# A change to a kernel

A Trainium2 kernel in raw Bass. Each change is traced through the code before it is run; then its result is given, and at the end why.

## The inputs

From the reference program:

~~~python
D_MODEL = 2048
BATCH = 1
SEQ = 256
DEPTH = 1
D_CONV = 512
N_CONV_GROUPS = 4
D_ATT = 1024
N_HEADS = 8
HEAD_DIM = 128
D_CFM = 512
N_CFM_GROUPS = 4
D_MIX = D_CONV + D_ATT + D_CFM
D_IN = 3 * D_CONV + 3 * D_ATT + 2 * D_CFM
SHORT_CONV_W = 3
CFM_CONV_W = 31
MOBA_BLOCK = 256
MOBA_TOPK = 3
Q_CHUNK = 64
N_GROUPS = 4
EXPERTS_PER_GROUP = 8
N_EXPERTS = N_GROUPS * EXPERTS_PER_GROUP
TOPK_IN_GROUP = 2
D_EXPERT = 512
ROW_BLOCK = 128
EPS = 1e-6
NEG = -1e30
kernel_name = 'hymba_parallel_conv_moba_conformer_hmoe'
_drawn_inputs = setup_inputs
def setup_inputs(seed: int = 0) -> dict:
    key = jax.random.key(seed)
    ks = jax.random.split(key, 20)
    L, D = DEPTH, D_MODEL
    def nrm(k, shape, scale):
        return jax.random.normal(k, shape, jnp.float32) * scale
    return {
        'x': nrm(ks[0], (BATCH, SEQ, D), 1.0),
        'norm1_g': 1.0 + nrm(ks[1], (L, D), 0.01),
        'w_in': nrm(ks[2], (L, D, D_IN), D ** -0.5),
        'conv_a_w': nrm(ks[3], (L, SHORT_CONV_W, D_CONV), SHORT_CONV_W ** -0.5),
        'conv_c_w': nrm(ks[4], (L, CFM_CONV_W, D_CFM), CFM_CONV_W ** -0.5),
        'conv_c_b': nrm(ks[5], (L, D_CFM), 0.01),
        'ln_c_g': 1.0 + nrm(ks[6], (L, D_CFM), 0.01),
        'ln_c_b': nrm(ks[7], (L, D_CFM), 0.01),
        'w_out': nrm(ks[8], (L, D_MIX, D), D_MIX ** -0.5),
        'norm2_g': 1.0 + nrm(ks[9], (L, D), 0.01),
        'router_g_w': nrm(ks[10], (L, D, N_GROUPS), D ** -0.5),
        'router_g_b': nrm(ks[11], (L, N_GROUPS), 0.01),
        'router_e_w': nrm(ks[12], (L, D, N_EXPERTS), D ** -0.5),
        'router_e_b': nrm(ks[13], (L, N_EXPERTS), 0.01),
        'w_gate': nrm(ks[14], (L, N_EXPERTS, D, D_EXPERT), D ** -0.5),
        'w_up': nrm(ks[15], (L, N_EXPERTS, D, D_EXPERT), D ** -0.5),
        'w_down': nrm(ks[16], (L, N_EXPERTS, D_EXPERT, D), D_EXPERT ** -0.5),
        'final_g': 1.0 + nrm(ks[17], (D,), 0.01),
    }
def setup_inputs(seed=0):
    import zlib
    import numpy as np
    out = dict(_drawn_inputs(seed))
    spreads = {}
    factors = {'norm1_g': 2.909,
     'conv_c_b': 3.441,
     'ln_c_g': 14.004,
     'ln_c_b': 49.054,
     'norm2_g': 3.218,
     'router_g_b': 8.883,
     'router_e_b': 19.693,
     'final_g': 180.779}
    for name, (base, spread) in spreads.items():
        noise = np.random.default_rng([zlib.crc32(name.encode()), seed]).standard_normal(out[name].shape)
        drawn = base * np.exp(spread * noise) if base else spread * noise
        out[name] = __import__('jax').numpy.asarray(drawn.astype(out[name].dtype))
    for name, factor in factors.items():
        out[name] = (out[name] * factor).astype(out[name].dtype)
    return out
~~~

## The kernel

This version passes the check below. Parts that the changes do not touch are left out, as marked.

~~~python
from contextlib import ExitStack
import concourse.bass as bass
from concourse import mybir
ALU = mybir.AluOpType
ACT = mybir.ActivationFunctionType
AX = mybir.AxisListType
F32 = mybir.dt.float32
F32R = mybir.dt.float32r
BF16 = mybir.dt.bfloat16
I32 = mybir.dt.int32
U32 = mybir.dt.uint32
P = 128
S = 256
T = S // P
D = 2048
C = D // P
NB = 512
J = NB // P
# ... lines 19 to 23 left out
SLOTS = 2 * S
W_ROWS = 64
OVER = SLOTS // W_ROWS - 1
HD = D // 2
EPS = 1e-6
STAGES = 4
CM = C // STAGES
PARTS = 3
CW = C * NB // STAGES
MASKED = -3.0e33
COL_BG, COL_CG, COL_XV, COL_Q, COL_K, COL_V, COL_A, COL_GATE = 0, 512, 1024, 1536, 2560, 3584, 4608, 5120
FIRST_BLOCKS = [COL_A, COL_GATE, COL_CG, COL_XV, COL_BG]
N_FIRST = len(FIRST_BLOCKS)
N_HALVES = N_HEADS // HALF_HEADS
OUT_BLOCK0 = N_FIRST + 3 * N_HALVES
MOE_BLOCK0 = OUT_BLOCK0 + D // NB
QUARTERS = 4
BLOCKS = D // NB
PIECES = 6
RING = 9
EARLY = 7
FIRST_LOADS = EARLY + 1
LENT_PIECE = 0
TURN = (7, 0, 8, 1, 2, 5, 6, 3, 4)
HALVED = (8, 9, 10, 11, 12, 13, 14)
CROWD_SLOTS = (0, 1, 5, 6, 7, 8)
FINAL_SLOT = 2
ROUND = 3
PIECE = C * NB // 2
# ... lines 53 to 59 stand in the diff
ROUNDS = (E - 1) // ROUND
assert MOE_BLOCK0 % 3 == 0 and PARTS == 3 and C % STAGES == 0
R_WA, R_WC = 0, TAPS_A
R_CB = R_WC + TAPS_C
R_LG, R_LB = R_CB + 1, R_CB + 2
N_PAR = R_LB + 1
def hybrid_moe_program(nc, a, out):
    with ExitStack() as ctx:
        def sb(name, shape, dt=F32):
            return ctx.enter_context(nc.sbuf_tensor(name, shape, dt))
        def sem(name):
            return ctx.enter_context(nc.semaphore(name))
        x_tok = sb("x_tok", [P, T, D])
        with ExitStack() as early:
            bias_d = early.enter_context(nc.sbuf_tensor("bias_d", [P, 3 * P], F32))
            rstdT = early.enter_context(nc.sbuf_tensor("rstdT", [P, S], F32))
            parT = early.enter_context(nc.sbuf_tensor("parT", [P, J, N_PAR], F32))
# ... lines 77 to 84 left out
        with ExitStack() as early:
            h_both = early.enter_context(nc.sbuf_tensor("h_both", [P, C * 2 * S], F32R))
            stage = [early.enter_context(nc.sbuf_tensor(f"stage{m}", [P, CW], F32)) for m in range(STAGES)]
            w_hi = [early.enter_context(nc.sbuf_tensor(f"w_hi{i}", [P, CW], F32R)) for i in range(PARTS)]
            w_lo = [early.enter_context(nc.sbuf_tensor(f"w_lo{i}", [P, CW], F32R)) for i in range(PARTS)]
# ... lines 90 to 98 left out
        assert Z0 + J * ZC - TMP0 >= HALF_HEADS * SOFT
        with ExitStack() as early:
            x_parts = early.enter_context(nc.sbuf_tensor("x_parts", [P, 2 * PIECE], F32R))
        zone_u = sb("zone_u", [P, max(Z0 + J * ZC, 2 * PIECE)])
        def u3(at, a_, b_, pat="p (a b) -> p a b"):
            return zone_u[:, at:at + a_ * b_].rearrange(pat, a=a_)
# ... lines 105 to 110 stand in the diff
        re = zone_u[:, T * D + 2 * NB:T * D + 2 * NB + C * E]
        qT, kT = u3(Q0, HALF_HEADS, S), u3(K0, HALF_HEADS, S)
        v_tok = u3(V0, T, NB)
        cvT, tmpT = u3(CV0, J, S), u3(TMP0, J, S)
        sqT = u3(HC0, J, S)
        hcT, zT = u3(HC0, J, HCW), u3(Z0, J, ZC)
# ... lines 117 to 127 left out
        y_rows = sb("y_rows", [P, HD])
# ... lines 129 to 131 left out
        before = sb("before", [P, P])
        g1 = sb("g1", [P, C])
# ... lines 134 to 143 left out
        sq_parts = sb("sq_parts", [P, T, BLOCKS])
# ... lines 145 to 171 left out
        lent_piece = sorted_rows[:, PIECE:2 * PIECE]
        yT_hi, yT_lo = (z[:, :].rearrange("p (c s) -> p c s", c=C) for z in (y_hi, y_lo))
        def x_of(z, t, c):
            return x_split[:, z, t, c // CM, c % CM, :]
        def x_block(z, t, b):
            return x_split[:, z, t, :, :, b * NB // C:(b + 1) * NB // C]
# ... lines 178 to 184 stand in the diff
        w_loaded = [sem(f"w_loaded{m}") for m in range(STAGES)]
        hi_made = sem("hi_made")
        lo_made = sem("lo_made")
        used = sem("used")
        consts = sem("consts")
        pads = sem("pads")
# ... lines 191 to 212 left out
        sum_sq = sem("sum_sq")
# ... lines 214 to 217 left out
        h_ready = sem("h_ready")
        turned = sem("turned")
        short_tap = sem("short_tap")
        turned_dve = sem("turned_dve")
        turned_act = sem("turned_act")
# ... lines 223 to 260 left out
        last_in = [[sem(f"last_in{e}_{q}") for q in range(QUARTERS)] for e in range(2)]
# ... lines 262 to 285 left out
        SS, MS, RT_, RSTD = col(0, 2), col(2, 2), col(4, 2), col(6, 2)
        NMAX, ESUM, ERCP, MAX = (small[:, 8 * i:8 * i + 8] for i in range(1, 5))
# ... lines 288 to 291 left out
        UPPER = slice(W_ROWS, 2 * W_ROWS)
        FINAL_PARTS = tuple((t, slice(lo, hi)) for t, lo, hi in ((0, 0, D // 2), (0, D // 2, D), (1, 0, D // 2),
# ... lines 294 to 296 left out
        w_in = a["w_in"][0].rearrange("(p c) n -> p c n", c=C)
        w_out = a["w_out"][0].rearrange("(c p) n -> p c n", p=P)
        def chunk(n):
            return n + 1
        def columns(w, c0):
            return [w[:, m * CM:(m + 1) * CM, bass.ds(c0, NB)] for m in range(STAGES)]
        def expert_pieces(e):
            gate, up, down = (a[n][0][bass.ds(e, 1)].rearrange("e (p x) n -> p (e x n)", p=P)
                              for n in ("w_gate", "w_up", "w_down"))
            half = [slice(h * PIECE, (h + 1) * PIECE) for h in range(2)]
            return [w[:, at] for at in half for w in (gate, up)] + [down[:, at] for at in half]
        HALF = (slice(0, PART), slice(PART, PIECE))
        def piece_at(e, k):
            n = PIECES * e + k
            assert n != LENT_PIECE
            if n < FIRST_LOADS:
                return n - (n > LENT_PIECE), 16
            turn, at = divmod(n - FIRST_LOADS, RING)
            slot = TURN[at]
# ... lines 316 to 323 stand in the diff
                if len(src.shape) == 3:
                    dst = dst.rearrange("p (c n) -> p c n", c=CM)
                sp.dma_start(dst, src).then_inc(w_loaded[m], 16)
        def split_hi(act, b, br, m):
            act.wait_ge(w_loaded[m], b * 16 + 16)
            if not (isinstance(b, int) and 4 * b + m < PARTS):
                act.wait_ge(used, chunk(4 * b + (m - PARTS)))
            nc.scalar.activation(w_hi[(br + m) % PARTS][:, :], stage[m][:, :], ACT.Copy).then_inc(hi_made, 1)
        def split_lo(dve, b, br, m):
            i = (br + m) % PARTS
            dve.wait_ge(hi_made, chunk(4 * b + m))
            nc.vector.tensor_tensor(w_lo[i][:, :], stage[m][:, :], w_hi[i][:, :].bitcast(F32),
                                    ALU.subtract).then_inc(lo_made, 1)
        def x_sorted_from(first):
            return sorted_rows[:, bass.ds(first, C * SLOTS)].rearrange("p (c n) -> p c n", c=C)[:, :, 0:W_ROWS]
        SCORE_BANK, TURN_BANK, OUT_BANK = (6, 7, 0, 1), (2, 3, 6, 7), (4, 5, 0, 1)
        SORT_BANK, GROUP = (1, 3, 6, 2, 7, 5), 4
        MEAN_BANK, VAR_BANK, MIXED_BANK = 6, 2, (2, 0)
        BACK_BANK, LAST_BANK, BACK_ORDER = (1, 3, 6, 7), (0, 2, 4, 5), (0, 2, 1, 3)
        IN_BANK, SECOND_BANK, FIRST_BACK = 0, 7, (1, 3, 6, 0)
        block = ctx.enter_context(nc.Block())
# ... lines 345 to 354 stand in the diff
                        sp.dma_start(par[row:row + src.shape[0], :], src).then_inc(par_loaded, 16)
                    sp.dma_start(g2[:, :], a["norm2_g"][0].rearrange("(p c) -> p c", c=C)).then_inc(router_loaded, 16)
                    sp.dma_start(g2r[:, :, :], a["norm2_g"][0].rearrange("(b p j) -> p b j", b=BLOCKS, j=J)).then_inc(router_loaded, 16)
                    sp.dma_start(rg.rearrange("p (b g) -> p b g", b=BLOCKS),
                                 a["router_g_w"][0].rearrange("(b p j) g -> p b (j g)", b=BLOCKS, j=J)).then_inc(router_loaded, 16)
# ... lines 360 to 363 left out
            with sp.Fori(0, N_HALVES) as f:
                for m, c0 in enumerate((COL_Q, COL_K, COL_V)):
                    load(sp, f * 3 + (N_FIRST + m), columns(w_in, f * NB + c0))
            def load_piece(k, src):
                sp.dma_start(ring[k][:, :], src).then_inc(piece_loaded[k], 16)
            gate_first, up_first, gate_last, up_last, down_first, down_last = range(PIECES)
            first = expert_pieces(0)
            for b in range(BLOCKS):
                load(sp, OUT_BLOCK0 + b, columns(w_out, b * NB))
                if b == 1:
                    sp.wait_ge(used, chunk(4 * OUT_BLOCK0 - 1))
                    load_piece(slot_of(0, up_first), first[up_first])
                    load_piece(slot_of(0, gate_last), first[gate_last])
            LAST_OUT = 4 * (MOE_BLOCK0 - 1)
            second, third = expert_pieces(1), expert_pieces(2)
            sp.wait_ge(lo_made, chunk(LAST_OUT + 1))
            load_piece(slot_of(0, up_last), first[up_last])
            sp.wait_ge(lo_made, chunk(LAST_OUT + 3))
            load_piece(slot_of(0, down_first), first[down_first])
            def lend(h):
                sp.dma_start(lent_piece[:, HALF[h]], first[gate_first][:, HALF[h]]).then_inc(lent_loaded[h], 16)
            sp.wait_ge(used, chunk(LAST_OUT + 1))
            lend(0)
            sp.wait_ge(used, chunk(LAST_OUT + 2))
            load_piece(slot_of(0, down_last), first[down_last])
            sp.wait_ge(used, chunk(LAST_OUT + 3))
# ... lines 390 to 397 left out
            def load_next(e, k, slot, src):
                lead = k - RING
                wait_used(e + lead // PIECES, lead % PIECES)
                load_piece(slot, src[k])
            def load_half(e, k, src, h):
                slot, part = slot_of(e, k), HALF[h]
                sp.dma_start(ring[slot][:, part], src[k][:, part]).then_inc(piece_loaded[slot], 16)
            for h in range(2):
                sp.wait_ge(sorted_done, CM * (h + 1))
# ... lines 407 to 410 left out
            for h in range(2):
                sp.wait_ge(sorted_done, CM * (h + 3))
# ... lines 413 to 430 left out
            with sp.Fori(1, ROUNDS) as i:
                for r in range(ROUND):
                    e = i * ROUND + r
                    src = expert_pieces(e)
# ... lines 435 to 437 left out
            def load_by_halves(e, src):
                for first in (gate_first, gate_last):
                    for k in (first, first + 1):
                        wait_used(e + (k - RING) // PIECES, (k - RING) % PIECES)
                    for h in range(2):
                        for k in (first, first + 1):
                            sp.dma_start(ring[slot_of(e, k)][:, HALF[h]], src[k][:, HALF[h]]).then_inc(
                                last_in[e - (E - 2)][first + h], 16)
            src = expert_pieces(E - 2)
# ... lines 447 to 449 left out
            src = expert_pieces(E - 1)
            load_by_halves(E - 1, src)
            wait_used(E - 2, 2)
            for j in range(J):
                k, at = down_first + j // 2, HALF[j % 2]
                sp.dma_start(ring[slot_of(E - 1, k)][:, at], src[k][:, at]).then_inc(last_loaded[j], 16)
# ... lines 456 to 461 left out
            def load_crowd(t, e):
                sp.wait_ge(down_used, J * t)
                for k, src in enumerate(expert_pieces(e)):
                    sp.dma_start(ring[CROWD_SLOTS[k]][:, :], src).then_inc(crowd_loaded[k], 16)
# ... lines 466 to 469 left out
            for i, (t, at) in enumerate(FINAL_PARTS):
                sp.wait_ge(fin_ready, i + 1)
                sp.dma_start(out[t * P:(t + 1) * P, at], x_tok[:, t, at]).then_inc(stored, 16)
            sp.wait_ge(stored, 16 * len(FINAL_PARTS))
        @block.gpsimd
        def _(pool):
            step = [0]
            def link(ins):
                step[0] += 1
                ins.then_inc(pool_step, 1)
                pool.wait_ge(pool_step, step[0])
            pool.memset(warm[:, :], 1.0).then_inc(warm_set, 1)
            pool.memset(ones[:, :], 1.0).then_inc(consts, 1)
            link(pool.memset(ident[:, :], 0.0))
# ... lines 484 to 487 left out
            link(pool.iota(bias_d[:, P:3 * P], pattern=[[1, 2 * P]], base=-P, channel_multiplier=-1,
# ... lines 489 to 493 left out
            link(pool.memset(before[:, :], 1.0))
# ... lines 495 to 498 left out
            link(pool.tensor_copy(before_b[:, :], before[:, :]))
            pool.tensor_tensor(from_b[:, :], ones_b[:, :], before_b[:, :], ALU.subtract).then_inc(consts, 1)
# ... lines 501 to 508 left out
            link(pool.memset(rw[:, :, GROUPS:GW], 0.0))
            pool.wait_ge(router_loaded, ROUTER_LOADS)
            pool.memset(rbias[:, GROUPS:GW], MASKED)
            scale = g2r[:, :, :].rearrange("p b j -> p (b j)").unsqueeze(2)
            pool.tensor_tensor(rw[:, :, 0:GROUPS], rg.rearrange("p (c g) -> p c g", c=C),
                               scale.broadcast_to([P, C, GROUPS]), ALU.mult).then_inc(rw_ready, 1)
            pool.tensor_tensor(rw[:, :, GW:], re.rearrange("p (c g) -> p c g", c=C),
                               scale.broadcast_to([P, C, E]), ALU.mult).then_inc(rw_ready, 1)
# ... lines 517 to 522 left out
        def _(act):
            step = [0]
            def link(ins):
                step[0] += 1
                ins.then_inc(act_step, 1)
                act.wait_ge(act_step, step[0])
            act.wait_ge(warm_set, 1)
# ... lines 530 to 550 stand in the diff
            def split_block(b, br, between):
                split_hi(act, b, br, 0)
                split_hi(act, b, br, 1)
                between()
                split_hi(act, b, br, 2)
                split_hi(act, b, br, 3)
            def nothing():
                pass
            def a_out():
                act.wait_ge(pads, 2)
                act.wait_ge(used, chunk(3))
                for j in range(J):
                    nc.scalar.activation(hcT[:, j, TAPS_C - 1:HCW], bank[j][:, S:], ACT.Copy).then_inc(proj_act, 1)
            def gate_out():
                act.wait_ge(used, chunk(7))
                for j in range(J):
                    nc.scalar.activation(tmpT[:, j, :], bank[4 + j][:, S:], ACT.Copy).then_inc(proj_act, 1)
# ... lines 568 to 570 left out
            def cg_out():
                act.wait_ge(used, chunk(11))
                for j in range(J):
                    nc.scalar.activation(zT[:, j, TAPS_A - 1:ZC], bank[j][:, S:], ACT.Copy).then_inc(proj_act, 1)
            def xv_out():
                act.wait_ge(used, chunk(15))
                for j in range(J):
                    nc.scalar.activation(xvT[:, j, :], bank[4 + j][:, S:], ACT.Copy).then_inc(proj_act, 1)
            for b, out_of_former in enumerate((a_out, gate_out, cg_out, xv_out), 1):
                split_block(b, b % 3, out_of_former)
            for m in range(PARTS):
                split_hi(act, N_FIRST, N_FIRST % 3, m)
            act.wait_ge(used, chunk(19))
            for j in range(J):
                nc.scalar.activation(bgT[:, j, :], bank[j][:, S:], ACT.Copy).then_inc(proj_act, 1)
            for j in range(J):
                act.wait_ge(y_f32, j + 1)
                nc.scalar.activation(yT_hi[:, j, :], tmpT[:, j, :], ACT.Copy).then_inc(y_hi_made, 1)
            for f in range(N_HALVES):
                b0, g = f * 3 + N_FIRST, f * HALF_HEADS
                kb, vb, nb = (N_FIRST + 1) % 3, (N_FIRST + 2) % 3, N_FIRST % 3
                split_hi(act, b0, nb, 3)
                split_hi(act, b0 + 1, kb, 0)
                split_hi(act, b0 + 1, kb, 1)
                act.wait_ge(used, chunk(4 * b0 + 3))
                for j in range(J):
                    nc.scalar.activation(qT[:, j, :], bank[4 + j][:, S:], ACT.Copy, scale=float(P) ** -0.5).then_inc(proj_act, 1)
                split_hi(act, b0 + 1, kb, 2)
                split_hi(act, b0 + 1, kb, 3)
                split_hi(act, b0 + 2, vb, 0)
                split_hi(act, b0 + 2, vb, 1)
                act.wait_ge(used, chunk(4 * b0 + 7))
                for j in range(J):
                    nc.scalar.activation(kT[:, j, :], bank[j][:, S:], ACT.Copy).then_inc(proj_act, 1)
                split_hi(act, b0 + 2, vb, 2)
                if f == N_HALVES - 1:
                    for j in range(J):
                        act.wait_ge(ln_centred, j + 1)
                        nc.scalar.activation(sqT[:, j, :], cvT[:, j, :], ACT.Square).then_inc(ln_square, 1)
                split_hi(act, b0 + 2, vb, 3)
                for h in range(HALF_HEADS):
                    act.wait_ge(neg_max, g + (h + 1))
                    for lo, hi, i in ((0, P, 2 * h), (P, 3 * P, 2 * h + 1)):
                        nc.scalar.activation(logits[:, h, lo:hi], logits[:, h, lo:hi], ACT.Exp, bias=NMAX[:, i:i + 1],
                                             accum_out=ESUM[:, i:i + 1]).then_inc(exps, 1)
# ... lines 616 to 620 left out
                act.wait_ge(used, chunk(4 * b0 + 11))
                for t in range(T):
                    nc.scalar.activation(v_tok[:, t, :], bank[4 + t][:, :], ACT.Copy).then_inc(proj_act, 1)
                for h in range(HALF_HEADS):
                    act.wait_ge(probs_turned, g + (h + 1))
                    nc.scalar.activation(logits[:, h, :], bank[TURN_BANK[h]][:, 0:SOFT], ACT.Copy).then_inc(probsT_ready, 1)
                for h in range(HALF_HEADS):
                    act.wait_ge(att_out, g + (h + 1))
                    nc.scalar.activation(yT_hi[:, bass.ds(g + (J + h), 1), :].rearrange("p a s -> p (a s)"),
                                         bank[OUT_BANK[h]][:, 0:S], ACT.Copy).then_inc(y_hi_made, 1)
                split_hi(act, b0 + 3, nb, 2)
            for j in range(J):
                act.wait_ge(ln_scaled, j + 1)
                nc.scalar.activation(cvT[:, j, :], cvT[:, j, :], ACT.Silu, bias=parT[:, j, R_LB:R_LB + 1],
                                     scale=parT[:, j, R_LG:R_LG + 1]).then_inc(ln_out, 1)
            for j in range(J):
                act.wait_ge(ln_out, j + 1)
                nc.scalar.activation(yT_hi[:, 3 * J + j, :], cvT[:, j, :], ACT.Copy).then_inc(y_hi_made, 1)
            split_hi(act, OUT_BLOCK0, OUT_BLOCK0 % 3, 3)
            nc.scalar.activation(warm[:, :], warm[:, :], ACT.Sqrt)
            def squares(b, t):
# ... lines 642 to 644 left out
                nc.scalar.activation(sq_out[t], x_tok[:, t, b * NB:(b + 1) * NB],
                                     ACT.Square, accum_out=sq_parts[:, t, b:b + 1]).then_inc(sq_made, 1)
            def rows_hi(b, t):
                act.wait_ge(mixed_added, T * b + t + 1)
                nc.scalar.activation(x_block(0, t, b), x_rows(t, b), ACT.Copy).then_inc(x_hi_made, 1)
            def turned_out(b):
                act.wait_ge(x_turned, T * b + 1)
                nc.scalar.activation(xT[:, 0, :], bank[4][:, :], ACT.Copy).then_inc(xT_act, 1)
# ... lines 653 to 659 left out
            def root_of_tile(t):
                act.wait_ge(mean_sq, T + t + 1)
                nc.scalar.activation(RT_[:, t:t + 1], MS[:, t:t + 1], ACT.Sqrt).then_inc(root, 1)
# ... lines 663 to 667 left out
            nc.scalar.activation(xT[:, 1, 0:NB // 2], bank[5][:, 0:NB // 2], ACT.Copy).then_inc(xT_half, 1)
# ... lines 669 to 671 left out
            for t in range(T):
                nc.scalar.activation(gexp[:, t, :], lg[:, t, 0:GW], ACT.Exp, bias=NEG_GM[:, t:t + 1],
                                     accum_out=GSUM[:, t:t + 1]).then_inc(gates_exp, 1)
# ... lines 675 to 677 left out
            def window(t):
                first = act.value_load(start_i[0:1, bass.ds(t, 1)], min_val=0, max_val=SLOTS)
                nc.scalar.activation(win, x_sorted_from(first), ACT.Copy).then_inc(win_ready, 1)
            def silu_rows(t, at=IN_BANK):
                act.wait_ge(root_made, t + 1)
                act.wait_ge(in_used, QUARTERS * t + QUARTERS)
                nc.scalar.activation(silu_g[:, :], bank[at][0:W_ROWS, :], ACT.Silu,
                                     scale=root_row[0:W_ROWS, :]).then_inc(silu_done, 1)
            def turned_rows(t):
# ... lines 687 to 689 left out
                nc.scalar.activation(gatesT[:, :], bank[4][:, 0:T * P], ACT.Copy).then_inc(gatesT_ready, 1)
                act.wait_ge(down_used, J * t + J)
                nc.scalar.activation(y_rows[:, 0:NB], bank[4][:, :], ACT.Copy).then_inc(y_act, 1)
# ... lines 693 to 696 left out
            def sort_out(c):
                act.wait_ge(sorted_done, c + 1)
                nc.scalar.activation(x_sorted[:, c, :], bank[SORT_BANK[c % len(SORT_BANK)]][:, :], ACT.Copy,
                                     scale=g2[:, c:c + 1]).then_inc(sorted_act, 1)
# ... lines 701 to 720 left out
            def final_squares(t, i):
                n = BACK_ORDER[i]
                act.wait_ge(returned, RETURNS * (E - 1) + RETURNS // 2 + t * (D // NB) + i + 1)
                nc.scalar.activation(zone_u[:, (4 * t + n) * NB:(4 * t + n + 1) * NB], x_tok[:, t, n * NB:(n + 1) * NB],
                                     ACT.Square, accum_out=sq_final[:, t, n:n + 1]).then_inc(fin_squared, 1)
            def final_root(t):
                act.wait_ge(fin_ms, t + 1)
                nc.scalar.activation(RT_[:, t:t + 1], MS[:, t:t + 1], ACT.Sqrt).then_inc(fin_root, 1)
# ... lines 729 to 736 left out
        def _(dve):
            step = [0]
            def link(ins):
                step[0] += 1
                ins.then_inc(dve_step, 1)
                dve.wait_ge(dve_step, step[0])
# ... lines 743 to 768 stand in the diff
                for m in range(STAGES):
                    split_lo(dve, b, br, m)
                    if between is not None:
                        between(m)
            def summed(n, j, at, former, scale=1.0):
                dve.wait_ge(proj_act, former + j + 1)
                V.scalar_tensor_tensor(at, bank[4 * (n % 2) + j][:, 0:S], scale, at, ALU.mult, ALU.add).then_inc(proj_sum, 1)
# ... lines 776 to 779 left out
            def gated(m):
# ... lines 781 to 791 left out
                for j in range(J):
                    V.tensor_scalar(cvT[:, j, :], hcT[:, j, 0:S], parT[:, j, R_WC:R_WC + 1],
                                    parT[:, j, R_CB:R_CB + 1], ALU.mult, ALU.add).then_inc(conv_tap, 1)
            def taps(first, last):
                with dve.Fori(first, last) as i:
                    for j in range(J):
                        dve.wait_ge(conv_tap, i * J + (j + 1 - J))
                        V.scalar_tensor_tensor(cvT[:, j, :], hcT[:, j, bass.ds(i, S)], parT[:, j, bass.ds(i + R_WC, 1)],
                                               cvT[:, j, :], ALU.mult, ALU.add).then_inc(conv_tap, 1)
# ... lines 801 to 809 left out
            def xv_out(m):
                if m == 1:
# ... lines 812 to 818 left out
                    for i in range(TAPS_A):
                        for j in range(J):
# ... lines 821 to 823 left out
                            else:
                                dve.wait_ge(short_tap, (i - 1) * J + j + 1)
                                ins = V.scalar_tensor_tensor(tmpT[:, j, :], zT[:, j, i:i + S], w, tmpT[:, j, :],
# ... lines 827 to 837 left out
            for j in range(J):
                dve.wait_ge(y_hi_made, j + 1)
                V.tensor_tensor(yT_lo[:, j, :], tmpT[:, j, :], yT_hi[:, j, :].bitcast(F32), ALU.subtract).then_inc(ya_ready, 1)
# ... lines 841 to 844 left out
            for f in range(N_HALVES):
# ... lines 846 to 878 left out
                if f == N_HALVES - 1:
                    dve.wait_ge(ln_mean, 1)
                    for j in range(J):
                        V.scalar_tensor_tensor(cvT[:, j, :], bank[MEAN_BANK][:, 0:S], -1.0 / NB, cvT[:, j, :], ALU.mult,
                                               ALU.add).then_inc(ln_centred, 1)
# ... lines 884 to 886 left out
                if f == N_HALVES - 1:
                    dve.wait_ge(ln_var, 1)
                    V.tensor_scalar(rstdT[:, :], bank[VAR_BANK][:, 0:S], 1.0 / NB, EPS, ALU.mult, ALU.add).then_inc(ln_eps, 1)
# ... lines 890 to 902 left out
                for h in range(HALF_HEADS):
                    dve.wait_ge(y_hi_made, g + (J + h + 1))
                    at = bass.ds(g + (J + h), 1)
                    V.tensor_tensor(yT_lo[:, at, :].rearrange("p a s -> p (a s)"), bank[OUT_BANK[h]][:, 0:S],
                                    yT_hi[:, at, :].bitcast(F32).rearrange("p a s -> p (a s)"),
                                    ALU.subtract).then_inc(att_copied, 1)
                split_lo(dve, b0 + 3, nb, 2)
            for j in range(J):
                dve.wait_ge(y_hi_made, J + N_HEADS + j + 1)
                V.tensor_tensor(yT_lo[:, 3 * J + j, :], cvT[:, j, :], yT_hi[:, 3 * J + j, :].bitcast(F32),
                                ALU.subtract).then_inc(yc_ready, 1)
            split_lo(dve, OUT_BLOCK0, OUT_BLOCK0 % 3, 3)
            def add_tile(b, t):
                at = x_tok[:, t, b * NB:(b + 1) * NB]
                V.tensor_tensor(at, at, bank[MIXED_BANK[b % 2] + t][:, :], ALU.add).then_inc(mixed_added, 1)
            def add_mixed(b):
                dve.wait_ge(used, chunk(4 * (OUT_BLOCK0 + b) + 3))
# ... lines 920 to 924 left out
            def rows_lo(b, t):
                dve.wait_ge(x_hi_made, T * b + t + 1)
                V.tensor_tensor(x_block(1, t, b), x_rows(t, b), x_block(0, t, b).bitcast(F32),
                                ALU.subtract).then_inc(x_lo_made, 1)
# ... lines 929 to 947 left out
            def mean_of_tile(t):
                after(did(V.tensor_reduce(SS[:, t:t + 1], sq_parts[:, t, :], AX.X, ALU.add)))
                V.tensor_scalar(MS[:, t:t + 1], SS[:, t:t + 1], 1.0 / D, EPS, ALU.mult, ALU.add).then_inc(mean_sq, 1)
            def root_of_tile(t):
                dve.wait_ge(root, T + t + 1)
                V.reciprocal(RSTD[:, t:t + 1], RT_[:, t:t + 1]).then_inc(h_ready, 1)
            def logits_of(t):
                dve.wait_ge(h_ready, T + t + 1)
# ... lines 956 to 983 left out
            dve.wait_ge(used, chunk(4 * (OUT_BLOCK0 + LAST) + 3))
# ... lines 985 to 1026 left out
            V.tensor_tensor(DIFF, emax[:, :, 1], emax[:, :, 0], ALU.subtract).then_inc(gates_in, 1)
            after(chosen)
            for t in range(T):
# ... lines 1030 to 1036 left out
                V.scalar_tensor_tensor(pick[:, t, :], iota_row[:, :], SLOT[:, T + t:T + t + 1],
                                       pick[:, t, :].bitcast(F32), ALU.is_equal, ALU.add).then_inc(pick_ready, 1)
# ... lines 1039 to 1055 left out
            def by_choice(of, values):
                for t in range(T):
                    first, second = values(t)
# ... lines 1059 to 1093 left out
            def made_roots(t):
                dve.wait_ge(gates_turned, t + 1)
                V.tensor_reduce(root_row[:, :], bank[4][:, 0:T * P], AX.X, ALU.add).then_inc(root_made, 1)
            def return_rows(t, h, banks):
                for i, n in enumerate(BACK_ORDER):
                    dve.wait_ge(scattered, RETURNS * t + (4 * h + i + 1))
                    at = x_tok[:, h, n * NB:(n + 1) * NB]
                    V.scalar_tensor_tensor(at, bank[banks[n]][:, :], gate_of[:, h, bass.ds(t, 1)], at, ALU.mult,
                                           ALU.add).then_inc(returned, 1)
# ... lines 1103 to 1113 left out
            def upper_rows(t):
# ... lines 1115 to 1117 left out
                V.tensor_copy(y_rows[:, NB:HD], bank[5][:, :]).then_inc(y_dve, 1)
# ... lines 1119 to 1172 left out
            with dve.If(flag > 0):
                mask, now, kept = crowd_mask[:, :], crowd_now[:, :, :], crowd_kept[:, :]
                for i in range(OVER):
# ... lines 1176 to 1178 left out
                    crowd_link(V.tensor_reduce(kept, now, AX.X, ALU.add))
                    V.tensor_scalar(rank[:, :, E + i], kept, starts[:, E + i:E + i + 1], None, ALU.subtract)
                    crowd_link(V.tensor_tensor(now, gate_of[:, :, 0:E], every, ALU.mult))
                    crowd_link(V.tensor_reduce(gate_of[:, :, E + i], now, AX.X, ALU.add))
                    crowd_link(V.tensor_tensor(now, root_of[:, :, 0:E], every, ALU.mult))
                    crowd_link(V.tensor_reduce(root_of[:, :, E + i], now, AX.X, ALU.add))
# ... lines 1185 to 1192 left out
            def final_mean(t):
                dve.wait_ge(fin_squared, (D // NB) * (t + 1))
                link(V.tensor_reduce(SS[:, t:t + 1], sq_final[:, t, :], AX.X, ALU.add))
                V.tensor_scalar(MS[:, t:t + 1], SS[:, t:t + 1], 1.0 / D, EPS, ALU.mult, ALU.add).then_inc(fin_ms, 1)
            final_mean(0)
            for i, (t, at) in enumerate(FINAL_PARTS):
                if i == 1:
                    final_mean(1)
                if at.start == 0:
                    dve.wait_ge(fin_root, t + 1)
                    link(V.reciprocal(RSTD[:, t:t + 1], RT_[:, t:t + 1]))
                V.scalar_tensor_tensor(x_tok[:, t, at], x_tok[:, t, at], RSTD[:, t:t + 1], final_w[:, at],
                                       ALU.mult, ALU.mult).then_inc(fin_ready, 1)
        @block.tensor
        def _(pe):
            M = nc.tensor
            def keep(n):
                for i in range(n):
                    M.matmul(bank[0][:, 0:P], ones_b[:, :], before_b[:, :], start=True, stop=True)
# ... lines 1212 to 1218 stand in the diff
                    if t == T - 1:
                        ins.then_inc(turned, 1)
            pe.wait_ge(consts, START_CONSTS)
            keep(KEEP_START)
# ... lines 1223 to 1234 stand in the diff
            def parts(b, br, m):
                pe.wait_ge(lo_made, chunk(4 * b + m))
                i = (br + m) % PARTS
                return w_hi[i][:, :], w_lo[i][:, :]
            def products(dst, pairs, start, stop):
# ... lines 1240 to 1245 stand in the diff
                        before_chunk(m)
# ... lines 1247 to 1260 stand in the diff
                    if before_chunk is not None:
                        before_chunk(m)
                    hi, lo = parts(b, br, m)
                    if by_tile is None or m < STAGES - 1:
                        order = [(i, t) for i in range(CM) for t in range(T)]
                    else:
                        order = [(i, t) for t in range(T) for i in range(CM)]
                    for i, t in order:
                        c, at, tt = m * CM + i, slice(i * NB, (i + 1) * NB), slice(t * P, (t + 1) * P)
                        ins = products(banks[t][:, :], ((left_hi[:, c, tt], hi[:, at]), (left_hi[:, c, tt], lo[:, at]),
                                                        (left_lo[:, c, tt], hi[:, at])), c == 0, c == C - 1)
# ... lines 1272 to 1291 stand in the diff
                ps = (N_FIRST + 2 * f) * J
                pe.wait_ge(att_copied, g + 2)
                channels(b0, N_FIRST % 3, bank[4:8])
                pe.wait_ge(att_copied, g + HALF_HEADS)
                pe.wait_ge(proj_sum, N_FIRST * J)
                def convolved_mean(m):
# ... lines 1298 to 1300 left out
                    for j in range(J):
                        pe.wait_ge(conv_tap, (TAPS_C - 1) * J + j + 1)
                        ins = M.matmul(bank[MEAN_BANK][:, 0:S], ones[:, :], cvT[:, j, :], start=(j == 0), stop=(j == J - 1))
                    ins.then_inc(ln_mean, 1)
                channels(b0 + 1, (N_FIRST + 1) % 3, bank[0:4], convolved_mean)
                def all_scores(m):
# ... lines 1307 to 1313 left out
                    for h in range(HALF_HEADS):
                        dst = bank[SCORE_BANK[h]]
                        M.matmul(dst[:, 0:P], qT[:, h, 0:P], kT[:, h, 0:P], start=True, stop=True)
                        M.matmul(dst[:, P:SOFT], qT[:, h, P:S], kT[:, h, :], start=True, stop=True).then_inc(scores, 1)
                    if f == N_HALVES - 1:
                        for j in range(J):
                            pe.wait_ge(ln_square, j + 1)
                            ins = M.matmul(bank[VAR_BANK][:, 0:S], ones[:, :], sqT[:, j, :], start=(j == 0), stop=(j == J - 1))
                        ins.then_inc(ln_var, 1)
                rows(b0 + 2, (N_FIRST + 2) % 3, bank[4:6], hT_hi, hT_lo, all_scores)
                if f == N_HALVES - 1:
                    pe.wait_ge(ln_eps, 1)
                for h in range(HALF_HEADS):
                    pe.wait_ge(probs_ready, g + (h + 1))
                    for i in range(3):
                        ins = M.transpose(bank[TURN_BANK[h]][:, i * P:(i + 1) * P], logits[:, h, i * P:(i + 1) * P], ident[:, :])
                    ins.then_inc(probs_turned, 1)
                pe.wait_ge(proj_act, pa + (2 * J + T))
                for h in range(HALF_HEADS):
                    pe.wait_ge(probsT_ready, g + (h + 1))
                    dst, hd = bank[OUT_BANK[h]], slice(h * P, (h + 1) * P)
                    M.matmul(dst[:, 0:P], v_tok[:, 0, hd], logits[:, h, 0:P], start=True, stop=True)
                    M.matmul(dst[:, P:S], v_tok[:, 0, hd], logits[:, h, P:2 * P], start=True, stop=False)
                    M.matmul(dst[:, P:S], v_tok[:, 1, hd], logits[:, h, 2 * P:SOFT], start=False, stop=True).then_inc(att_out, 1)
# ... lines 1338 to 1346 left out
            def turn_tile(b, t):
                x_j = x_tok[:, t, b * NB:(b + 1) * NB].rearrange("p (k j) -> p j k", j=J)
# ... lines 1349 to 1393 left out
            for t in range(T):
                dst = bank[4 + t][:, 0:E]
# ... lines 1396 to 1430 left out
            def gate_up(t, q, gate, up, rows_of, into=IN_BANK, part=range(C // QUARTERS)):
                half, dst = (q % 2) * PART, bank[into]
# ... lines 1433 to 1495 left out
            def first_expert(q):
                pe.wait_ge(sorted_dve, CM // 2 * (q + 1))
                pe.wait_ge(sorted_act, CM // 2 * (q + 1))
# ... lines 1499 to 1619 left out
~~~

## The check

Each version is built for the chip and then run in the instruction-level simulator with its race detector on. The run must end, and the outputs must be finite and agree with the reference within bounds. A version can fail by a data race, a semaphore race, a deadlock, NaN or inf, wrong values, a read of memory that it has not written, or a refusal by the build. The simulator fills memory that was never written with NaN and refuses most reads of bytes that still belong to an earlier tile.

## Change 1, to the kernel above

~~~diff
--- before.py
+++ after.py
@@ -53,7 +53,7 @@
 PART = PIECE // 2
 HC = C // 2
 KEEP_ROUTE, KEEP_PICK = 20, 24
-KEEP_START, KEEP_ROOT, KEEP_SPLIT = 64, 16, 40
+KEEP_START, KEEP_ROOT, KEEP_SPLIT = 48, 8, 6
 GW = 8
 RW = GW + E
 RETURNS = 2 * BLOCKS
@@ -105,6 +105,7 @@
         hT_hi, hT_lo = (h_both[:, :].rearrange("p (c z s) -> p z c s", c=C, z=2)[:, z] for z in range(2))
         h_tok = u3(0, T, D)
         h_tok_c = zone_u[:, 0:T * D].rearrange("p (t k c) -> p t c k", t=T, c=C)
+        x_tok_c = x_tok[:, :, :].rearrange("p t (k c) -> p t c k", c=C)
         x_split = x_parts[:, :].rearrange("p (q z t c k) -> p z t q c k", q=QUARTERS, z=2, t=T, c=CM)
         par = zone_u[0:N_PAR, T * D:T * D + NB]
         rg = zone_u[:, T * D + NB:T * D + NB + C * GROUPS]
@@ -178,7 +179,12 @@
         def x_rows(t, b):
             return x_tok[:, t, b * NB:(b + 1) * NB].rearrange("p (k q c) -> p q c k", q=QUARTERS, c=CM)
         bank = [ctx.enter_context(nc.psum_tensor(f"bank{i}", [P, NB], F32)) for i in range(8)]
-        x_loaded = [sem(f"x_loaded{t}") for t in range(T)]
+        x_loaded = [[sem(f"x_loaded{t}_{h}") for h in range(2)] for t in range(T)]
+        w_early = sem("w_early")
+        first_hi = sem("first_hi")
+        first_lo = sem("first_lo")
+        rstd_made = sem("rstd_made")
+        h_quarter = [sem(f"h_quarter{q}") for q in range(2)]
         par_loaded = sem("par_loaded")
         g1_loaded = sem("g1_loaded")
         router_loaded = sem("router_loaded")
@@ -316,8 +322,8 @@
             return slot, 16 * (turn + 1 + (slot < EARLY) + sum(m <= n and TURN[m - FIRST_LOADS] == slot for m in HALVED))
         def slot_of(e, k):
             return piece_at(e, k)[0]
-        def load(sp, b, chunks):
-            for m, src in enumerate(chunks):
+        def load(sp, b, chunks, first=0):
+            for m, src in list(enumerate(chunks))[first:]:
                 if not (isinstance(b, int) and b == 0):
                     sp.wait_ge(lo_made, chunk(4 * b + (m - 4)))
                 dst = stage[m][:, :]
@@ -345,10 +351,16 @@
         @block.sync
         def _(sp):
             for t in range(T):
-                sp.dma_start(x_tok[:, t, :], a["x"][0, t * P:(t + 1) * P, :]).then_inc(x_loaded[t], 16)
+                for h in range(2):
+                    at = slice(h * HD, (h + 1) * HD)
+                    sp.dma_start(x_tok[:, t, at], a["x"][0, t * P:(t + 1) * P, at]).then_inc(x_loaded[t][h], 16)
             sp.dma_start(g1[:, :], a["norm1_g"][0].rearrange("(p c) -> p c", c=C)).then_inc(g1_loaded, 16)
+            chunks = columns(w_in, FIRST_BLOCKS[0])
+            for c in range(0, CM, 2):
+                sp.dma_start(stage[0][:, c * NB:(c + 2) * NB].rearrange("p (c n) -> p c n", c=2),
+                             chunks[0][:, c:c + 2, :]).then_inc(w_loaded[0] if c else w_early, 16)
             for n, c0 in enumerate(FIRST_BLOCKS):
-                load(sp, n, columns(w_in, c0))
+                load(sp, n, columns(w_in, c0), 0 if n else 1)
                 if n == 0:
                     for row, src in ((R_WA, a["conv_a_w"][0]), (R_WC, a["conv_c_w"][0]), (R_CB, a["conv_c_b"]),
                                      (R_LG, a["ln_c_g"]), (R_LB, a["ln_c_b"])):
@@ -530,21 +542,35 @@
             nc.scalar.activation(warm[:, :], warm[:, :], ACT.Sqrt).then_inc(warm_set, 1)
             act.wait_ge(warm_set, 2)
             for t in range(T):
-                act.wait_ge(x_loaded[t], 16)
-                nc.scalar.activation(h_tok[:, t, :], x_tok[:, t, :], ACT.Square, accum_out=SS[:, t:t + 1]).then_inc(sum_sq, 1)
+                for h in range(2):
+                    at = slice(h * HD, (h + 1) * HD)
+                    act.wait_ge(x_loaded[t][h], 16)
+                    nc.scalar.activation(h_tok[:, t, at], x_tok[:, t, at], ACT.Square,
+                                         accum_out=sq_parts[:, t, h:h + 1]).then_inc(sum_sq, 1)
                 act.wait_ge(mean_sq, t + 1)
                 nc.scalar.activation(RT_[:, t:t + 1], MS[:, t:t + 1], ACT.Sqrt).then_inc(root, 1)
-            split_hi(act, 0, 0, 0)
-            act.wait_ge(g1_loaded, 16)
+            def first_chunk_hi(c):
+                at = slice(c * NB, (c + 1) * NB)
+                nc.scalar.activation(w_hi[0][:, at], stage[0][:, at], ACT.Copy).then_inc(first_hi, 1)
             def turned_hi(ks):
                 for k in ks:
                     act.wait_ge(turned, k + 1)
                     for i in range(2):
-                        ins = nc.scalar.activation(hT_hi[:, 2 * k + i, :], bank[4 + k % 4][:, i * S:(i + 1) * S], ACT.Copy,
-                                                   scale=g1[:, 2 * k + i:2 * k + i + 1])
-                    ins.then_inc(turned_act, 1)
-            turned_hi(range(4))
+                        nc.scalar.activation(hT_hi[:, 2 * k + i, :], bank[4 + k % 4][:, i * S:(i + 1) * S], ACT.Copy,
+                                             scale=g1[:, 2 * k + i:2 * k + i + 1]).then_inc(turned_act, 1)
+            act.wait_ge(w_early, 16)
+            first_chunk_hi(0)
+            act.wait_ge(rstd_made, 1)
+            nc.scalar.activation(h_tok_c[:, T - 1, CM:2 * CM, :], x_tok_c[:, T - 1, CM:2 * CM, :], ACT.Copy,
+                                 scale=RSTD[:, T - 1:T]).then_inc(h_quarter[1], 1)
+            act.wait_ge(g1_loaded, 16)
+            turned_hi(range(1))
+            first_chunk_hi(1)
+            act.wait_ge(w_loaded[0], 16)
+            nc.scalar.activation(w_hi[0][:, 2 * NB:], stage[0][:, 2 * NB:], ACT.Copy).then_inc(hi_made, 1)
+            turned_hi(range(1, 2))
             split_hi(act, 0, 0, 1)
+            turned_hi(range(2, 4))
             split_hi(act, 0, 0, 2)
             turned_hi(range(4, C // 2))
             split_hi(act, 0, 0, 3)
@@ -743,26 +769,42 @@
             V = nc.vector
             dve.sem_inc(att_copied, HALF_HEADS)
             for t in range(T):
-                dve.wait_ge(sum_sq, t + 1)
+                dve.wait_ge(sum_sq, 2 * t + 2)
+                link(V.tensor_tensor(SS[:, t:t + 1], sq_parts[:, t, 0:1], sq_parts[:, t, 1:2], ALU.add))
                 V.tensor_scalar(MS[:, t:t + 1], SS[:, t:t + 1], 1.0 / D, EPS, ALU.mult, ALU.add).then_inc(mean_sq, 1)
                 dve.wait_ge(root, t + 1)
-                link(V.reciprocal(RSTD[:, t:t + 1], RT_[:, t:t + 1]))
-                V.tensor_scalar(h_tok[:, t, :], x_tok[:, t, :], RSTD[:, t:t + 1], None, ALU.mult).then_inc(h_ready, 1)
-            split_lo(dve, 0, 0, 0)
+                if t == 0:
+                    link(V.reciprocal(RSTD[:, t:t + 1], RT_[:, t:t + 1]))
+                    V.tensor_scalar(h_tok[:, t, :], x_tok[:, t, :], RSTD[:, t:t + 1], None, ALU.mult).then_inc(h_ready, 1)
+            def scaled(cs):
+                return V.tensor_scalar(h_tok_c[:, T - 1, cs, :], x_tok_c[:, T - 1, cs, :], RSTD[:, T - 1:T], None, ALU.mult)
+            def first_chunk_lo(c):
+                at = slice(c * NB, (c + 1) * NB)
+                dve.wait_ge(first_hi, c + 1)
+                V.tensor_tensor(w_lo[0][:, at], stage[0][:, at], w_hi[0][:, at].bitcast(F32), ALU.subtract).then_inc(first_lo, 1)
+            def turned_lo(cs):
+                for c in cs:
+                    dve.wait_ge(turned_act, c + 1)
+                    at = (c % 2) * S
+                    V.scalar_tensor_tensor(hT_lo[:, c, :], bank[4 + c // 2 % 4][:, at:at + S], g1[:, c:c + 1],
+                                           hT_hi[:, c, :].bitcast(F32), ALU.mult, ALU.subtract).then_inc(turned_dve, 1)
+            V.reciprocal(RSTD[:, T - 1:T], RT_[:, T - 1:T]).then_inc(rstd_made, 1)
+            dve.wait_ge(rstd_made, 1)
+            scaled(slice(0, CM)).then_inc(h_quarter[0], 1)
+            first_chunk_lo(0)
             dve.wait_ge(g1_loaded, 16)
-            def turned_lo(ks):
-                for k in ks:
-                    dve.wait_ge(turned_act, k + 1)
-                    for i in range(2):
-                        c = 2 * k + i
-                        ins = V.scalar_tensor_tensor(hT_lo[:, c, :], bank[4 + k % 4][:, i * S:(i + 1) * S], g1[:, c:c + 1],
-                                                     hT_hi[:, c, :].bitcast(F32), ALU.mult, ALU.subtract)
-                    ins.then_inc(turned_dve, 1)
-            turned_lo(range(4))
+            turned_lo(range(2))
+            first_chunk_lo(1)
+            dve.wait_ge(hi_made, 1)
+            V.tensor_tensor(w_lo[0][:, 2 * NB:], stage[0][:, 2 * NB:], w_hi[0][:, 2 * NB:].bitcast(F32),
+                            ALU.subtract).then_inc(lo_made, 1)
+            turned_lo(range(2, CM))
+            scaled(slice(2 * CM, C)).then_inc(h_ready, 1)
             split_lo(dve, 0, 0, 1)
-            turned_lo(range(4, C // 2))
-            for m in range(2, STAGES):
-                split_lo(dve, 0, 0, m)
+            turned_lo(range(CM, 2 * CM))
+            split_lo(dve, 0, 0, 2)
+            turned_lo(range(2 * CM, C))
+            split_lo(dve, 0, 0, 3)
             dve.wait_ge(par_turned, 1)
             V.tensor_copy(parT[:, :, :], bank[7][:, 0:J * N_PAR].rearrange("p (j n) -> p j n", j=J)).then_inc(par_ready, 1)
             def split_block(b, br, between=None):
@@ -1212,7 +1254,7 @@
             def turn(ks, t):
                 for k in ks:
                     if k >= 4:
-                        pe.wait_ge(turned_dve, k - 3)
+                        pe.wait_ge(turned_dve, 2 * (k - 3))
                     for i in range(2):
                         ins = M.transpose(bank[4 + k % 4][:, i * S + t * P:i * S + (t + 1) * P],
                                           h_tok_c[:, t, 2 * k + i, :], ident[:, :])
@@ -1223,12 +1265,14 @@
             pe.wait_ge(h_ready, 1)
             turn(range(4), 0)
             keep(KEEP_ROOT)
-            pe.wait_ge(h_ready, T)
-            turn(range(4), 1)
+            pe.wait_ge(h_quarter[0], 1)
+            turn(range(2), T - 1)
+            pe.wait_ge(h_quarter[1], 1)
+            turn(range(2, 4), T - 1)
             keep(KEEP_SPLIT)
             def turn_params():
                 pe.wait_ge(par_loaded, 16 * 5)
-                pe.wait_ge(turned_dve, C // 2)
+                pe.wait_ge(turned_dve, C)
                 for j in range(J):
                     ins = M.transpose(bank[7][:, j * N_PAR:(j + 1) * N_PAR], par[:, j * P:(j + 1) * P], ident[0:N_PAR, 0:N_PAR])
                 ins.then_inc(par_turned, 1)
@@ -1240,6 +1284,14 @@
                 for i, (stationary, moving) in enumerate(pairs):
                     ins = M.matmul(dst, stationary, moving, start=start and i == 0, stop=stop and i == 2)
                 return ins
+            def channel_pair(dst, hi, lo, c, i, j):
+                at = slice(i * NB + j * P, i * NB + (j + 1) * P)
+                both = h_both[:, c * 2 * S:(c + 1) * 2 * S]
+                if c < C - 1:
+                    M.matmul(dst[:, :], hi[:, at], both, start=(c == 0), stop=False)
+                    return M.matmul(dst[:, 0:S], lo[:, at], hT_hi[:, c, :], start=False, stop=False)
+                M.matmul(dst[:, 0:S], lo[:, at], hT_hi[:, c, :], start=False, stop=False)
+                return M.matmul(dst[:, :], hi[:, at], both, start=False, stop=True)
             def channels(b, br, banks, before_chunk=None):
                 for m in range(STAGES):
                     if before_chunk is not None:
@@ -1247,14 +1299,7 @@
                     hi, lo = parts(b, br, m)
                     for j in range(J):
                         for i in range(CM):
-                            c, at = m * CM + i, slice(i * NB + j * P, i * NB + (j + 1) * P)
-                            both = h_both[:, c * 2 * S:(c + 1) * 2 * S]
-                            if c < C - 1:
-                                M.matmul(banks[j][:, :], hi[:, at], both, start=(c == 0), stop=False)
-                                ins = M.matmul(banks[j][:, 0:S], lo[:, at], hT_hi[:, c, :], start=False, stop=False)
-                            else:
-                                M.matmul(banks[j][:, 0:S], lo[:, at], hT_hi[:, c, :], start=False, stop=False)
-                                ins = M.matmul(banks[j][:, :], hi[:, at], both, start=False, stop=True)
+                            ins = channel_pair(banks[j], hi, lo, m * CM + i, i, j)
                     ins.then_inc(used, 1)
             def rows(b, br, banks, left_hi, left_lo, before_chunk=None, by_tile=None):
                 for m in range(STAGES):
@@ -1272,20 +1317,30 @@
                         if by_tile is not None and m == STAGES - 1:
                             by_tile(i, t, ins)
                     ins.then_inc(used, 1)
-            def turned_chunks(m):
+            for m in range(STAGES):
                 if m == 1:
+                    pe.wait_ge(h_ready, T)
                     for k in range(4, C // 2):
                         for t in range(T):
                             turn((k,), t)
-                pe.wait_ge(turned_dve, (m + 1) * CM // 2)
                 if m == STAGES - 1:
                     turn_params()
-            for b in range(N_FIRST):
+                for i in range(CM):
+                    c = m * CM + i
+                    if c < 2:
+                        pe.wait_ge(first_lo, c + 1)
+                    else:
+                        pe.wait_ge(lo_made, chunk(m))
+                    pe.wait_ge(turned_dve, c + 1)
+                    for j in range(J):
+                        ins = channel_pair(bank[j], w_hi[m % PARTS], w_lo[m % PARTS], c, i, j)
+                ins.then_inc(used, 1)
+            for b in range(1, N_FIRST):
                 if b == 1:
                     pe.wait_ge(par_ready, 1)
                 if b in (2, 3, 4):
                     pe.wait_ge(proj_sum, J * (b - 1))
-                channels(b, b % 3, bank[4 * (b % 2):4 * (b % 2) + 4], turned_chunks if b == 0 else None)
+                channels(b, b % 3, bank[4 * (b % 2):4 * (b % 2) + 4])
             pe.wait_ge(proj_sum, 4 * J)
             for f in range(N_HALVES):
                 b0, g, pa = f * 3 + N_FIRST, f * HALF_HEADS, f * (2 * J + T) + N_FIRST * J
~~~

### Trace

1. The hunks, in order.
- KEEP_START, KEEP_ROOT and KEEP_SPLIT shrink; they count filler matmuls into bank 0.
- `x_tok_c` is a strided view of `x_tok`, matching `h_tok_c`.
- `x_loaded` becomes [T][2]. New semaphores: `w_early`, `first_hi`, `first_lo`, `rstd_made`, `h_quarter[0..1]`.
- `load` gains `first`. The sync queue loads x by halves and stage[0] in two DMAs.
- ACT: half squares into `sq_parts`, chunk 0 split in pieces, one quarter of tile 1's h, and `turned_act` per channel.
- DVE: the halves are summed, tile 1 is scaled in pieces, and `turned_dve` counts per channel.
- PE: new waits, `channel_pair`, and block 0 written out with channel outermost.

2. Loads. CM = 4 and CW = 16*512/4 = 2048, so `range(0, CM, 2)` gives c = 0 and c = 2, each filling 1024 columns of stage[0]. c = 0 raises `w_early` to 16 and c = 2 raises `w_loaded[0]` to 16. `load(..., 0 if n else 1)` then starts block 0 at m = 1. Block 1 m = 0 raises `w_loaded[0]` to 32, and `split_hi` waits for 1*16+16 = 32. Every wait has a single meaning, since each of the two early DMAs has its own semaphore.

3. Can the block 1 DMA overwrite stage[0] too soon? It waits for `lo_made` 1, raised by DVE's subtraction over `2*NB:`. That instruction follows both `first_chunk_lo` calls on DVE's queue. The Trainium skill's TensorE page describes ACT and DVE as strict FIFO, and its VectorE page has an unheld next op start after the pipe empties. ACT's reads precede it through `first_hi` 2 and `hi_made` 1. All readers are covered.

4. Statistics. For t = 0 ACT raises `sum_sq` to 2, for t = 1 to 4; DVE waits `2 * t + 2`. `sq_parts` is [P, 2, 4] and columns 0 and 1 are written before the sum reads them. The sum is linked before MS reads SS. `mean_sq` and `root` each still end at 2 = T, which later `T + t + 1` waits assume. For t = 1 the reciprocal raises `rstd_made`, and both DVE and ACT wait for it before using RSTD.

5. Tile 1 of h. DVE writes channels 0-3, ACT channels 4-7, DVE channels 8-15. The views agree: index k*16 + c in both `x_tok_c` and `h_tok_c`. The elements interleave along the row but are disjoint. Do they clash with the squares that used `h_tok` as scratch? All four are complete before `rstd_made`, through `sum_sq` 4, `mean_sq` 2 and `root` 2. PE reads k = 0,1 (channels 0-3) after `h_quarter[0]`, k = 2,3 (4-7) after `h_quarter[1]`, and k = 4..7 (8-15) after `h_ready` T. `h_ready` gets one increment at t = 0 and one from the last scaling: 2. The counts meet.

6. Chunk 0 of the weights. PE for c = 0,1 waits `first_lo` 1,2; DVE made each after `first_hi`, so the hi part is also written. For c = 2,3 it waits `chunk(0)` = `lo_made` 1, and that subtraction waited `hi_made` 1. The hi pieces 0:512, 512:1024, 1024:2048 tile w_hi[0]. m = 3 reuses w_hi[0] after `used` 1 on ACT; DVE reaches w_lo[0] after `hi_made` 4, which follows that wait.

7. Deadlock, walking the queues. PE turns k = 0,1 after `h_quarter[0]`: `turned` 2. ACT writes its quarter before any `turned` wait, so k = 2,3 follow: `turned` 4. ACT does k = 0, piece 1, the remainder, k = 1, split 1, k = 2,3, split 2. DVE does channels 0,1, piece 1, the remainder, channels 2,3, then scales 8-15. PE's m = 0 needs `turned_dve` 4 and `lo_made` 1, both earlier than that scaling, and m = 1 needs `h_ready` 2, just after it.

8. Middle trip. k = 4 waits `turned_dve` 2, k = 7 waits 8. DVE's channels 4-7 need `turned_act` 8 from `turned` 4, and split 1 needs only `hi_made` 2. Neither depends on k = 4..7. Then `turned` 5..8 free ACT's `turned_hi(range(4, 8))` and DVE's channels 8-15. At m = 3 `turn_params` waits `turned_dve` 16; split 3 needs `used` 1 and comes before DVE's `par_turned` wait. No cycle appears, and the final counts are 16 and 16.

9. Turn banks. Bank 4 holds k = 0, then k = 4. The overwrite waits for both of DVE's channels, each of which waited for ACT's. Bank 7 likewise takes parameters after all 16. Write against read is ordered.

10. Is read against read still ordered? Previously `turned_act` came after both halves of a bank; now DVE may read `bank[4][:, 0:S]` for channel 0 while ACT reads the S: half for channel 1. Nothing printed orders those two reads. The Trainium skill's PSUM page says that such reads in one bank and quadrant raise `PSUM_COLLISION` on silicon. Bytes are disjoint and neither access writes, so no value depends on their order as data. The check runs in the simulator, and whether its detector counts two reads as a conflict is not shown. The partner of the printed `xT[:, 1, 0:NB // 2]` copy from bank 5 is left out, so that copy does not settle whether a bank is shared by halves between engines. This remains open as a possible B.

11. Block 0 arithmetic. `channel_pair` carries the removed body verbatim. Each bank[j] begins with start at c = 0 over all 512 columns; later channels add, and c = 15 ends with `hi` over the whole bank. Making channels outermost only interleaves four separate banks. `keep` writes bank 0 earlier on the same queue, and the c = 0 start clears it. `both` needs hT_hi and hT_lo of channel c: `turned_dve` c+1 closes both. `used` rises once per m.

12. Operands: ACT copy with a [P,1] scale in SBUF, DVE `tensor_scalar` through strided SBUF views, both legal. Eight more semaphores are taken (two for x, six new); the total is partly left out, so no limit is shown exceeded. Left-out users of the renamed counts cannot be judged.

13. Weighing. Counts, buffer reuse and queue order all close. The riskiest new access is DVE's per-channel PSUM read beside ACT's read of the same bank; as data it is closed by `dve.wait_ge(turned_act, c + 1)` and `pe.wait_ge(turned_dve, 2 * (k - 3))`, leaving only two reads unordered. A pass is the likelier forecast, with a bank conflict as the main doubt.

Verdict before the run: it passes the check (chance of passing: 73 in 100).

### Result

The version failed with a data race.

~~~text
PsumBankConflict: PSUM bank conflict (core 0): DVE READ(bank4) and the earlier Activation READ(bank4) both use PSUM bank 4, partitions 0-31, and nothing orders them: the earlier instruction is Activation instruction #11 and engine DVE is only synchronized with Activation instructions through #10.
Prior Instruction I-558 : ACT Activation out=[dt.float32r@h_both_set+512:[[8192, 128], [1, 256]]] in=[dt.float32@bank4_set+256:[[512, 128], [1, 256]], 0, dt.float32@g1_set+1:[[16, 128], [1, 1]], 0] func=ActivationFunctionType.Copy  update:S[turned_act]++1
Current Instruction I-1190 : DVE TensorScalarPtr wait:S[turned_act]>=1 out=[dt.float32r@h_both_set+256:[[8192, 128], [1, 256]]] in=[dt.float32@bank4_set:[[512, 128], [1, 256]], dt.float32@g1_set:[[16, 128], [1, 1]], dt.float32@h_both_set:[[8192, 128], [1, 256]]] op0=AluOpType.mult reverse0=False op1=AluOpType.subtract reverse1=False apply_transpose=False is_tensor_scalar_addr=False is_scalar_tensor_tensor=True is_tensor_tensor_scan=False negate_second_output=False  update:S[turned_dve]++1
~~~

## Trying a fix

Step 10 found it: DVE I-1190, channel 0, waits only `turned_act` >= 1, while ACT I-558 (#11), channel 1, reads the other half of bank4. The repair makes DVE wait for both ACT reads of the pair's bank.

~~~diff
--- before.py
+++ after.py
@@ -785,5 +785,5 @@
             def turned_lo(cs):
                 for c in cs:
-                    dve.wait_ge(turned_act, c + 1)
+                    dve.wait_ge(turned_act, c // 2 * 2 + 2)
                     at = (c % 2) * S
                     V.scalar_tensor_tensor(hT_lo[:, c, :], bank[4 + c // 2 % 4][:, at:at + S], g1[:, c:c + 1],
~~~

Channels 0 and 1 now wait for 2, channels 2 and 3 for 4, up to 16 at the end, so every DVE read of a turn bank follows both ACT reads. ACT reaches 2 before piece 1 and 4 before split 1, neither needing the later DVE work, so no cycle forms. PE's counts are unchanged. The remaining doubt is a second fault hidden behind the first, such as a left-out user of a changed count. Chance of passing: 88 in 100.

The patched version passed the check.

The pass confirms that waiting for both ACT copies of a turn bank closes the reported conflict without a deadlock; the patched version was not run on a chip. The patch cures the fault at the one wait in `turned_lo`. It gives up only the overlap of DVE's even channel with ACT's copy of the odd one. No left-out user of a changed count made the check fail.

## Why change 1 failed

Two engines may not access one PSUM bank and quadrant at the same time, reads and disjoint columns included; the rule comes from the Trainium skill's PSUM page. Before the change `ins.then_inc(turned_act, 1)` came once per bank, after both halves, so DVE's wait covered both copies. With one increment per channel, the same gap opens at every even c, while an odd c waits for both.

A run on a chip would be harmed if the reads overlapped: that page measures such reads as `PSUM_COLLISION`, with mostly wrong data read. This kernel on a chip: not run.

The trace in hindsight. The forecast was wrong. Step 10 found the exact pair and then left it open: "whether its detector counts two reads as a conflict is not shown". It weighed disjoint bytes without a write as a possible pass. The PSUM page that it cites counts reads against reads, and the check runs with its race detector on. With `c + 1` = 1 and two `turned_act` increments per bank, that was enough to forecast a data race.

Step 13 repeats the error: `dve.wait_ge(turned_act, c + 1)` does close the access as data, but it is the very line that leaves the bank open, and the two unordered reads were weighed as only a doubt. Step 9's "Write against read is ordered" holds, but it covers only PE's overwrite; the patched version leaves that order as it was.

Step 3 misstates the VectorE page, which says that a next op that is not held starts before the pipe empties. Its conclusion about stage[0] rests on the queue order and did not cause the failure.

To carry over. When a change splits one semaphore increment per PSUM bank into one per half, check that each access of a second engine to that bank and quadrant is still ordered before or after every access of the first engine to it, reads and disjoint columns included.
